# A change to a kernel

A Trainium2 kernel in raw Bass. Each change is traced through the code before it is run; then its result is given, and at the end why.

## The inputs

From the reference program:

~~~python
D_MODEL = 1024
BATCH = 1
SEQ = 256
DEPTH = 1
HEAD_DIM = 64
DA_HEADS = 8
DA_V_DIM = 2 * HEAD_DIM
NSA_HEADS = 16
NSA_GROUPS = 2
NSA_HPG = NSA_HEADS // NSA_GROUPS
CMP_BLOCK = 32
CMP_STRIDE = 16
CMP_HIDDEN = 256
SLC_BLOCK = 64
SLC_TOPN = 16
WIN = 512
Q_BLOCK = 128
SLC_Q_BLOCK = 64
D_FF = 2816
ROPE_THETA = 10000.0
EPS = 1e-6
NEG_INF = -1e30
FORCE_SCORE = 1e9
DA_QK_W = DA_HEADS * 2 * HEAD_DIM
DA_V_W = DA_HEADS * DA_V_DIM
NSA_Q_W = NSA_HEADS * HEAD_DIM
NSA_KV_W = NSA_GROUPS * HEAD_DIM
NSA_GATE_W = 3 * NSA_HEADS
IN_WIDTHS = (DA_QK_W, DA_QK_W, DA_V_W, NSA_Q_W) + (NSA_KV_W,) * 6 + (NSA_GATE_W, D_MODEL, D_MODEL)
D_IN = sum(IN_WIDTHS)
DEPTH_2 = 2
N_A_LAYERS = DEPTH_2 // 2
N_B_LAYERS = DEPTH_2 - N_A_LAYERS
CONV_WIDTH = 31
N_HEADS = 16
HEAD_DIM_2 = D_MODEL // N_HEADS
D_FF_2 = 4 * D_MODEL
D_PLE = 256
NEG_BIG = -1e30
_drawn_inputs = setup_inputs
def setup_inputs(seed=0):
    out = dict(first_inputs(seed))
    for name, value in second_inputs(seed + 1).items():
        if name != "x":
            out[name + "_2"] = value
    return out
def setup_inputs(seed=0):
    import zlib
    import numpy as np
    out = dict(_drawn_inputs(seed))
    spreads = {}
    factors = {'da_head_norm': 2.89,
     'cmp_pos': 3.552,
     'ffn2_norm': 3.022,
     'mix_norm_2': 3.41,
     'conv_b_pw1_2': 8.0,
     'conv_b_dw_2': 4.125,
     'conv_ln_g_2': 3.139,
     'conv_ln_b_2': 8.0,
     'conv_b_pw2_2': 2.698,
     'kv_norm_2': 5.931,
     'ple_norm_2': 8.0}
    for name, (base, spread) in spreads.items():
        noise = np.random.default_rng([zlib.crc32(name.encode()), seed]).standard_normal(out[name].shape)
        drawn = base * np.exp(spread * noise) if base else spread * noise
        out[name] = __import__('jax').numpy.asarray(drawn.astype(out[name].dtype))
    for name, factor in factors.items():
        out[name] = (out[name] * factor).astype(out[name].dtype)
    return out
~~~

## The kernel

This version passes the check below. Parts that the changes do not touch are left out, as marked.

~~~python
from contextlib import ExitStack
import numpy as np
import concourse.bass as bass
from concourse import mybir
F32 = mybir.dt.float32
F32R = mybir.dt.float32r
BF16 = mybir.dt.bfloat16
ALU = mybir.AluOpType
ACT = mybir.ActivationFunctionType
AX_X = mybir.AxisListType.X
P = 128
T = 256
TT = T // P
D = 1024
KD = D // P
F1 = 2816
F2 = 4096
CH = 512
# ... lines 19 to 21 left out
EPS = 1e-6
# ... lines 23 to 26 left out
QSCALE = 0.125
HEADS = 16
# ... lines 29 to 35 left out
def constants():
    f = np.float32
    parts, at, off = [], {}, 0
    def put(name, a):
        nonlocal off
        a = np.asarray(a, f).reshape(P, -1)
        at[name] = (off, a.shape[1])
        off += a.shape[1]
        parts.append(a)
    i = np.arange(P)
    put("ident", np.eye(P))
    tri = (i[:, None] <= i[None, :])
    put("inv_d", np.full((P, P), 1.0 / D))
    put("tri", np.concatenate([np.zeros((P, P)), tri, np.ones((P, P))], 1))
    inv = (1.0 / (f(10000.0) ** (np.arange(0, 64, 2, dtype=f) / f(64)))).astype(f)
    pos = (i[:, None] + P * np.arange(TT)[None, :]).astype(f)
    ang = (pos[:, :, None] * inv).astype(f)
    put("cos", np.concatenate([np.cos(ang), np.cos(ang)], 2))
    put("sin", np.concatenate([-np.sin(ang), np.sin(ang)], 2))
    n = np.arange(16)
# ... lines 56 to 65 stand in the diff
N_CONST = CONST_AT["causal"][0]
class Chunk:
    def __init__(self, cols, width, units, reader="dve"):
        self.cols, self.width, self.units, self.reader = cols, width, units, reader
        self.second = {}
def plan(W):
# ... lines 72 to 82 left out
        layers[name] = chunks
    def plain(w, n, k_units, width=CH, start=0, reader="dve"):
        v = kview(w)
        return [Chunk([(v, start + i * width)], width, k_units, reader) for i in range(n)]
    def dual(a, b, n, b0=0):
        return [Chunk([(kview(a), i * 256), (kview(b), b0 + i * 256)], 256, [4, 4]) for i in range(n)]
    layers, order, units = {}, [], []
# ... lines 90 to 122 left out
    for c in order:
        read[c.reader] += 1
        c.nth_read = read[c.reader]
    return layers, order, units
T_GROUPS = [("norm0", 4), ("ffn1_up", 11), ("norm1", 4), ("y_da", 4), ("y_ns", 4), ("m", 4), ("norm2", 4),
            ("ffn2_up", 11), ("norm3", 4), ("norm4", 4), ("up0", 16), ("norm5", 4), ("emb0", 1), ("norm6", 4),
            ("norm6q", 4), ("y_fox", 4), ("norm7", 4), ("up1", 16), ("norm8", 4), ("emb1", 1)]
T_AT = {}
_n = 0
for _name, _k in T_GROUPS:
# ... lines 133 to 139 stand in the diff
    A_AT[_name] = _n
    _n += _k
ACT_PARTS = {"ffn1_up": 0, "ffn2_up": 11, "pw1": 22, "up0": 26, "up1": 34}
class Steps:
    def __init__(self, eng, sem):
        self.eng, self.sem, self.n, self.loop = eng, sem, 0, 0
    def done(self, ins):
        ins.then_inc(self.sem, 1)
        self.n += 1
        self.eng.wait_ge(self.sem, self.n + self.loop)
def block_kernel(nc, W, consts, out):
    layers, order, units = plan(W)
    with ExitStack() as ctx:
        sb = lambda n, s, d=F32: ctx.enter_context(nc.sbuf_tensor(n, s, d))
        sem = lambda n: ctx.enter_context(nc.semaphore(n))
        def scoped(*specs):
            with ExitStack() as c:
                return [c.enter_context(nc.sbuf_tensor(n, sh, d)) for n, sh, d in specs]
# ... lines 158 to 171 left out
        sums = sb("sums", [P, 4])
        mean = sb("mean", [P, 4])
        rstd = sb("rstd", [P, 4])
        half = sb("half", [P, 32])
# ... lines 176 to 182 left out
        with ExitStack() as mix:
            msb = lambda n, sh, d=F32: mix.enter_context(nc.sbuf_tensor(n, sh, d))
# ... lines 185 to 188 left out
            qa = msb("qa", [P, TT, D])
            qr = msb("qr", [P, TT, D])
            kT = msb("kT", [P, KD, T])
            ksT = msb("ksT", [P, 2, T])
            kwT = msb("kwT", [P, 2, T])
            vs = msb("vs", [P, TT, P])
            vw = msb("vw", [P, TT, P])
            gl = msb("gl", [P, TT, 48])
# ... lines 197 to 203 stand in the diff
            cstat = msb("cstat", [P, 3, TT * HEADS])
# ... lines 205 to 223 stand in the diff
        probsT = xn
        rows_g = s[:].rearrange("p a b c -> p (a b c)")[:, 1024:1152]
        rows_w = s[:].rearrange("p a b c -> p (a b c)")[:, 0:1024]
        lam_in = s[:].rearrange("p a b c -> p (a b c)")[:, 1536:1792].rearrange("p (a d) -> p a d", a=4)
# ... lines 228 to 234 left out
        ps = ctx.enter_context(nc.psum_tensor("ps", [P, 8, CH], F32))
# ... lines 236 to 238 left out
        def const(name):
            o, w = CONST_AT[name]
            return cst[:, o:o + w]
        ident = const("ident")
        tri = const("tri")
        cos = const("cos").rearrange("p (t d) -> p t d", t=TT)
        sin = const("sin").rearrange("p (t d) -> p t d", t=TT)
        cmask = const("cmask").rearrange("p (t n) -> p t n", t=TT)
        cvalid = const("cvalid").rearrange("p (t n) -> p t n", t=TT)
# ... lines 248 to 252 left out
        read_dve = sem("read_dve")
# ... lines 254 to 258 left out
        t_lo = sem("t_lo")
        aux_tr = sem("aux_tr")
        aux_cp = sem("aux_cp")
# ... lines 262 to 298 left out
        conv_dve = sem("conv_dve")
        conv_pool = sem("conv_pool")
        mean_done = sem("mean_done")
        centred = sem("centred")
# ... lines 303 to 308 stand in the diff
        cT_lo = sem("cT_lo")
        emb_in = sem("emb_in")
        bf_in = sem("bf_in")
        f_abs = sem("f_abs")
        f_exp = sem("f_exp")
        f_ln = sem("f_ln")
        lf_ready = sem("lf_ready")
        zero_ready = sem("zero_ready")
        bias_rows = sem("bias_rows")
# ... lines 318 to 376 left out
        ATT = {"da": 0, "ns": 8, "fox": 24}
# ... lines 378 to 383 left out
        def _(pool):
            g = nc.gpsimd
            steps = Steps(pool, pool_step)
            for k in range(RING):
                g.memset(half[:, k:k + 1], -0.5).then_inc(lo_ready, 1)
            for k in range(RING):
                g.memset(half[:, RING + k:RING + k + 1], -0.5).then_inc(unit_used, 1)
            for k in range(2):
                g.memset(half[:, 8 + k:9 + k], -0.5).then_inc(read_dve, 1)
                g.memset(half[:, 10 + k:11 + k], -0.5).then_inc(read_act, 1)
                g.memset(half[:, 12 + k:13 + k], -0.5).then_inc(t_lo, 1)
            steps.done(g.memset(half[:, 14:32], -0.5))
            def rsqrt(n, name):
# ... lines 397 to 400 left out
                g.tensor_tensor(out=rstd[:, 0:2], in0=mean[:, 0:2], in1=half[:, 0:2], op=ALU.pow).then_inc(rstd_ready, 1)
            rsqrt(NORM["norm0"], "norm0")
            pool.wait_ge(read_dve, 2 + layers["ffn1_down"][1].nth_read)
            w2 = W["cmp_w2"][0]
            for d_ in range(2):
                pool.dma_start(w2k[:, :, d_, :], w2[0].rearrange("(k p) d -> p k d", p=P)).then_inc(w2_in, 16)
# ... lines 407 to 419 left out
            g.tensor_tensor(out=cstat[:, 2, 0:16], in0=cstat[:, 1, 0:16], in1=half[:, 0:16], op=ALU.pow).then_inc(y_rstd, 1)
            rsqrt(NORM["norm2"], "norm2")
            pool.wait_ge(read_dve, 2 + layers["out"][1].nth_read)
            pool.dma_start(fin_gain, W["final_norm"].rearrange("(a d) -> a d", a=1).partition_broadcast(P)).then_inc(fin_in, 16)
            pool.wait_ge(read_dve, 2 + layers["ffn2_down"][1].nth_read)
            pool.dma_start(b_pw1[:], W["conv_b_pw1_2"].partition_broadcast(P)).then_inc(conv_in, 16)
            pool.dma_start(b_pw2[:], W["conv_b_pw2_2"].partition_broadcast(P)).then_inc(conv_in, 16)
            g.memset(ubuf[:, :, 0:TAPS - 1], 0.0).then_inc(zero_ready, 1)
            rsqrt(NORM["fin0"], "fin0")
            rsqrt(NORM["norm3"], "norm3")
            for ct in POOL_TILES:
                pool.wait_ge(aux_cp, A_AT["glu"] + ct // 2 + 1)
                steps.done(g.tensor_scalar(conv[:, ct], ubuf[:, ct, 0:T], taps[:, ct, 0:1],
                                           gcol[:, GAIN["conv_b_dw_2"], ct:ct + 1], ALU.mult, ALU.add))
                for k in range(1, TAPS):
                    steps.done(g.tensor_scalar(sq[:, ct], ubuf[:, ct, k:k + T], taps[:, ct, k:k + 1], 0.0,
                                               ALU.mult, ALU.add))
                    last = g.tensor_tensor(out=conv[:, ct], in0=conv[:, ct], in1=sq[:, ct], op=ALU.add)
                    if k < TAPS - 1:
# ... lines 439 to 454 stand in the diff
            rsqrt(NORM["norm7"], "norm7")
            pool.wait_ge(read_dve, 2 + layers["down1"][1].nth_read)
            pool.dma_start(emb[:], W["p_2"][1].rearrange("b (t p) d -> p (b t) d", p=P)).then_inc(emb_in, 16)
            rsqrt(NORM["norm8"], "norm8")
            rsqrt(NORM["fin1"], "fin1")
        @block.scalar
        def _(act):
# ... lines 462 to 530 left out
            def up(name, func, w):
# ... lines 532 to 547 left out
                def lag(j, i=None):
                    for q in range(groups):
                        t = T_AT[name] + j * groups + q
                        at = (j * groups + q) * 512
# ... lines 552 to 595 left out
            a.activation(gates[:], gl[:], ACT.Sigmoid).then_inc(gates_ready, 1)
            for v, c in enumerate(layers["cmp"]):
                split_next(c)
                chunk_done(c)
                a.activation(g1[0:30, v, :], ps[0:30, 2 * (c.index % 2), 0:256], ACT.Gelu_apprx_tanh).then_inc(read_act, 1)
            act.wait_ge(cmp_sub, 1)
            a.activation(sc[:], sc[:], ACT.Exp).then_inc(cmp_exp, 1)
# ... lines 603 to 631 left out
            for j, c in enumerate(layers["pw1"]):
                split_next(c)
                act.wait_ge(read_dve, 2 + c.nth_read)
# ... lines 635 to 648 left out
            for q in range(KD // 2):
                act.wait_ge(centred, q + 1)
                a.activation(sq[:, 2 * q:2 * q + 2], conv[:, 2 * q:2 * q + 2], ACT.Square).then_inc(squared, 1)
            def silu(ct):
                if ct % 2 == 0:
                    act.wait_ge(normed, ct // 2 + 1)
# ... lines 655 to 663 left out
            def ffn_ple(i, n_b, n_c, gain_c):
                up(f"up{i}", ACT.Relu, 512)
                residual(f"down{i}", n_b, f"ple_norm_2.{i}")
                act.wait_ge(tr_done, T_AT[f"emb{i}"] + 1)
# ... lines 668 to 679 left out
            a.activation(fz[:, 2], fz[:, 1], ACT.Exp).then_inc(f_exp, 1)
            act.wait_ge(f_exp, 1)
            a.activation(fz[:, 3], fz[:, 2], ACT.Ln, bias=1.0).then_inc(f_ln, 1)
            chunk_done(layers["f"][0])
            hi_groups("norm6q", hT_hi, "mix_norm_2.1")
# ... lines 685 to 691 left out
        def _(dve):
            v = nc.vector
            steps = Steps(dve, dve_step)
# ... lines 695 to 708 left out
            def lo_groups(name, hi, lo, gain=None, groups=range(4)):
                for j in groups:
# ... lines 711 to 718 left out
                    ins.then_inc(t_lo, 1)
            def norm(name, gain, h):
# ... lines 721 to 726 left out
                v.tensor_tensor_reduce(out=xn[:, 0, 0:CH], in0=x[:, 0, h * CH:(h + 1) * CH],
                                       in1=x[:, 0, h * CH:(h + 1) * CH], scale=1.0, scalar=0.0, op0=ALU.mult,
                                       op1=ALU.add, accum_out=sums[:, 2 * h:2 * h + 1]).then_inc(sum_dve, 1)
# ... lines 730 to 739 left out
            def up(name, w, off):
# ... lines 741 to 747 left out
                def one(j, i=None):
# ... lines 749 to 756 left out
                    ins.then_inc(read_dve, 1)
                    if j > 0:
                        lag(j - 1, i)
                def lag(j, i=None):
                    for q in range(groups):
                        t = T_AT[name] + j * groups + q
                        at = (j * groups + q) * 512
# ... lines 764 to 766 left out
                        v.tensor_tensor(lo[:, sl], psT[:, t % 2, :], hi[:, sl].bitcast(F32),
                                        ALU.subtract).then_inc(t_lo, 1)
# ... lines 769 to 775 left out
            def residual(name, scale, norm_name, gain):
                for h, c in enumerate(layers[name]):
# ... lines 778 to 784 left out
                    ins.then_inc(read_dve, 1)
# ... lines 786 to 797 left out
            def aux(name, j=0):
                n = A_AT[name] + j
                dve.wait_ge(aux_tr, n + 1)
                return psT[:, n % 4, :]
            def copied(ins):
                ins.then_inc(aux_cp, 1)
            def copy_groups(name, first, dst, scale):
                for j in range(4):
                    b = aux(name, first + j)
                    copied(v.tensor_scalar(dst[:, 2 * j:2 * j + 2, :], b.rearrange("p (k t) -> p k t", k=2), scale,
                                           None, ALU.mult))
# ... lines 809 to 815 left out
            v.tensor_reduce(lam[:, 0:2], lam_in[:, 0:4:2, :], AX_X, ALU.add).then_inc(lam_sum, 1)
# ... lines 817 to 822 left out
            copied(v.tensor_copy(pos[:].rearrange("p k j -> p (k j)"), aux("const", 3)[:, 0:32]))
            dve.wait_ge(aux_cp, 4)
# ... lines 825 to 828 left out
            v.tensor_scalar(lam[:, 4:5], lam[:, 5:6], -LAM_INIT, None, ALU.add).then_inc(consts_ready, 1)
# ... lines 830 to 841 left out
            before = steps.n
            with dve.Fori(0, 2) as i:
                steps.loop = i * 4
                for j, c in enumerate(in_a[0:2]):
# ... lines 846 to 850 left out
                    ins.then_inc(read_dve, 1)
            assert steps.n - before == 4
            steps.n, steps.loop = before + 8, 0
            for j, c in enumerate(in_a[4:8]):
# ... lines 855 to 860 left out
                ins.then_inc(read_dve, 1)
                if j >= 2:
                    dve.wait_ge(read_dve, 2 + c.nth_read)
# ... lines 864 to 869 left out
            for t in range(TT):
# ... lines 871 to 875 left out
                if t == TT - 1:
                    ins.then_inc(read_dve, 1)
                    dve.wait_ge(read_dve, 2 + c.nth_read)
# ... lines 879 to 886 left out
            for t in range(TT):
# ... lines 888 to 890 left out
                if t == TT - 1:
                    ins.then_inc(read_dve, 1)
                    dve.wait_ge(read_dve, 2 + c.nth_read)
# ... lines 894 to 908 left out
            dve.wait_ge(aux_cp, A_AT["raw_cmp"] + 2)
            for k in range(2):
                for g_ in range(2):
                    src = cin[k][:, g_, :].rearrange("p (n j) -> p j n", j=8)
                    for jh in range(2):
                        ins = v.tensor_tensor(blk_full[:, k, 8 * jh:8 * jh + 8, 15 * g_:15 * g_ + 15],
                                              src[:, :, jh:jh + 15],
                                              pos[:, k, 8 * jh:8 * jh + 8].unsqueeze(2).broadcast_to([P, 8, 15]), ALU.add)
            steps.done(ins)
            steps.done(v.tensor_copy(blocks_hi[:], blk_full))
            v.tensor_tensor(blocks_lo[:], blk_full, blocks_hi[:].bitcast(F32), ALU.subtract).then_inc(blocks_ready, 1)
            copy_groups("q_cmp", 0, kT, QSCALE)
            for c in layers["cmp"]:
                split_next(c)
# ... lines 923 to 928 stand in the diff
                v.tensor_copy(g1k[:, kt, :, 0:15], bh[:, 0, kt, :].rearrange("p (g n) -> p g n", g=2))
                for g_ in range(2):
# ... lines 931 to 950 stand in the diff
            dve.wait_ge(cmp_exp, 1)
# ... lines 952 to 972 stand in the diff
            copy_groups("qk_da", 0, qaT, QSCALE)
            copy_groups("qk_da", 4, kT, 1.0)
            def attention(kind, o_out):
                n = ATT_STEPS[kind]
                total = TT * n
                def info(q):
                    tok = q // n
                    return ATT[kind] + q, tok, q % n, P * (tok + 1)
                def maxima(q):
                    st, tok, _, w = info(q)
# ... lines 983 to 986 left out
                def scale(q):
                    st, tok, h, w = info(q)
# ... lines 989 to 1011 left out
                def copy_t(q):
                    st, tok, h, w = info(q)
# ... lines 1014 to 1017 left out
                    v.tensor_copy(probsT[:, st % 2, 0:blocks * P],
                                  ps[:, 6:8, :].rearrange("p a b -> p (a b)")[:, 0:blocks * P]).then_inc(probsT_ready, 1)
                def read_o(tok, b):
                    st = ATT[kind] + tok * n + (b + 1) * n // 2
                    dve.wait_ge(pv_done, st)
                    o_out(tok, b, st % 8).then_inc(o_read, 1)
                for q in range(total + 4):
# ... lines 1025 to 1030 left out
                    done = q - 3
# ... lines 1032 to 1042 left out
            copy_groups("q_ns", 0, qaT, QSCALE)
# ... lines 1044 to 1048 left out
            v.tensor_reduce(cstat[:, 0, 0:16], sqv.rearrange("p (h e) -> p h e", e=P), AX_X, ALU.add).then_inc(y_sum, 1)
            dve.wait_ge(y_rstd, 1)
            yh = yv.rearrange("p (h e) -> p h e", e=P)
            v.tensor_tensor(yh, yh, cstat[:, 2, 0:16].unsqueeze(2).broadcast_to([P, 16, P]), ALU.mult).then_inc(xn_ready, 2)
# ... lines 1053 to 1056 left out
            def merged(name, first, at):
                for n, c in enumerate(layers[name]):
# ... lines 1059 to 1067 left out
                    ins.then_inc(read_dve, 1)
                    if not first:
                        dve.wait_ge(read_dve, 2 + c.nth_read)
# ... lines 1071 to 1086 left out
            dve.wait_ge(zero_ready, 1)
# ... lines 1088 to 1092 left out
            def convolve(n):
                for ct, k in todo[:n]:
# ... lines 1095 to 1099 left out
                    else:
                        dve.wait_ge(aux_cp, A_AT["glu"] + ct // 2 + 1)
# ... lines 1102 to 1110 left out
            for j, c in enumerate(chunks):
# ... lines 1112 to 1118 left out
                ins.then_inc(read_dve, 1)
# ... lines 1120 to 1132 left out
            for q in range(KD // 2):
                cp = conv[:, 2 * q:2 * q + 2]
                v.tensor_tensor(cp, cp, ps[:, 2, 0:T].unsqueeze(1).broadcast_to([P, 2, T]),
                                ALU.subtract).then_inc(centred, 1)
            for t in range(TT):
                ins = v.tensor_tensor(x[:, t, :], x[:, t, :], b_pw2[:], ALU.add)
# ... lines 1139 to 1150 stand in the diff
            residual("pw2", 1.0, "norm4", "ffn_norm_2.0")
            def ffn_ple(i, n_b, n_c, gain_c):
                up(f"up{i}", 512, 0)
                residual(f"down{i}", 1.0, n_b, f"ple_norm_2.{i}")
                dve.wait_ge(t_hi, T_AT[f"emb{i}"] + 1)
                v.tensor_tensor(eT_lo[:].rearrange("p k t -> p (k t)"), psT[:, 0, :],
                                eT_hi[:].rearrange("p k t -> p (k t)").bitcast(F32), ALU.subtract).then_inc(t_lo, 1)
                for j, c in enumerate(layers[f"ple{i}"]):
# ... lines 1159 to 1163 left out
                    dve.wait_ge(read_act, 2 + layers[f"ple{i}"][j - 1].nth_read)
# ... lines 1165 to 1168 left out
                    ins.then_inc(read_dve, 1)
                    dve.wait_ge(read_dve, 2 + c.nth_read)
# ... lines 1171 to 1176 left out
            for j, c in enumerate(layers["kv"]):
# ... lines 1178 to 1183 left out
                ins.then_inc(read_dve, 1)
# ... lines 1185 to 1188 left out
            for t in range(TT):
                ins = v.scalar_tensor_tensor(out=fz[:, 0, t], in0=bank(c, t)[:, 0:HEADS], scalar=rstd[:, t:t + 1],
                                             in1=b_f[:], op0=ALU.mult, op1=ALU.add)
            ins.then_inc(read_dve, 1)
            dve.wait_ge(read_dve, 2 + c.nth_read)
            steps.done(v.tensor_scalar(fz[:, 1], fz[:, 0], -1.0, None, ALU.mult))
            v.tensor_tensor(fz[:, 1], fz[:, 1], fz[:, 0], ALU.min).then_inc(f_abs, 1)
# ... lines 1196 to 1223 stand in the diff
                                       ps[:, 4 + b, :].rearrange("p (h e) -> p h e", e=64),
                                       rowinv[:, s0:s0 + 2, :].rearrange("p s m -> p (s m)").unsqueeze(2)
                                       .broadcast_to([P, 8, 64]), ALU.mult)
            attention("fox", o_fox)
            dve.wait_ge(o_read, 12)
            v.tensor_copy(weight[:, 0, 1:2], qf[:, 0, 0:1]).then_inc(xn_ready, 1)
# ... lines 1230 to 1234 left out
        def _(pe):
            t_ = nc.tensor
            def products(c, lhs_hi, lhs_lo, i=None, per=0, need=None, rows=P, tiles=TT, before=None):
                k_ = 0 if i is None else per * i
                w = width(c)
                n_k = sum(c.units)
                k0 = 0
                for q, nk in enumerate(c.units):
                    u = c.u0 + q
                    if before and before[0] == q:
                        before[1]()
                    pe.wait_ge(lo_ready, RING + u + 1 + k_)
                    hi, lo = (unit_view(x_, u % RING, nk, w) for x_ in (w_hi, w_lo))
                    for k in range(nk):
                        kt = k0 + k
                        if need and kt % 2 == 0:
                            need(kt)
                        for t in range(tiles):
                            o = ps[0:rows, 2 * (c.index % 2) + t, 0:w]
                            ah, al = lhs_hi(kt, t), lhs_lo(kt, t)
                            t_.matmul(o, ah, hi[:, k, :], start=(kt == 0), stop=False)
                            t_.matmul(o, ah, lo[:, k, :], start=False, stop=False)
                            ins = t_.matmul(o, al, hi[:, k, :], start=False, stop=(kt == n_k - 1))
                    ins.then_inc(unit_used, 1)
                    k0 += nk
            def banks_free(c):
                if c.index >= 2:
                    b = order[c.index - 2]
                    pe.wait_ge({"dve": read_dve, "act": read_act}[b.reader], 2 + b.nth_read)
            def tokens(t, hi):
                return lambda kt, tok: t[:, kt, tok * P:(tok + 1) * P]
            h_hi, h_lo = tokens(hT_hi, 1), tokens(hT_lo, 0)
            g_hi, g_lo = tokens(gT_hi, 1), tokens(gT_lo, 0)
            y_hi, y_lo = tokens(yT_hi, 1), tokens(yT_lo, 0)
            def need_groups(name):
                return lambda kt: pe.wait_ge(t_lo, 2 + T_AT[name] + kt // 2 + 1)
            def transposes(name, src, src_count):
                if src_count:
                    pe.wait_ge(xn_ready, src_count)
                if T_AT[name]:
                    pe.wait_ge(t_lo, 2 + T_AT[name])
# ... lines 1276 to 1282 left out
            def norm_t(name, h):
                if h == 0 and T_AT[name]:
                    pe.wait_ge(t_lo, 2 + T_AT[name])
# ... lines 1286 to 1293 left out
            def plain(name, lhs_hi, lhs_lo, need, norm_in=None, norm_out=None):
                for j, c in enumerate(layers[name]):
                    banks_free(c)
                    before = None
                    if j == 0 and norm_in:
                        before = (1, lambda: norm_t(norm_in, 1))
                    if j == len(layers[name]) - 1 and norm_out:
                        before = (len(c.units) - (1 if len(c.units) < 4 else 2), lambda: norm_t(norm_out, 0))
                    products(c, lhs_hi, lhs_lo, need=need if j == 0 else None, before=before)
            def paired(name, lhs_hi, lhs_lo, need=None, norm_in=None):
# ... lines 1304 to 1313 left out
                with pe.Fori(0, len(chunks) // 2) as i:
                    for j, c in enumerate(chunks[0:2]):
                        pe.wait_ge(free, c.nth_read + i * 2)
                        products(c, lhs_hi, lhs_lo, i, 4)
            def up(name, w, norm_name):
# ... lines 1319 to 1322 left out
                def tr(j, i=None):
                    c = chunks[j]
                    k_ = 0 if i is None else 2 * i
                    pe.wait_ge(read_dve, 2 + c.nth_read + k_)
                    for q in range(groups):
                        t0 = T_AT[name] + j * groups + q
                        pe.wait_ge(t_lo, t0 + 1 + k_ * groups)
# ... lines 1330 to 1334 left out
                need = need_groups(norm_name)
# ... lines 1336 to 1338 left out
                def one(j, i=None):
                    c = chunks[j]
                    pe.wait_ge(read_dve, c.nth_read + (0 if i is None else 2 * i))
# ... lines 1342 to 1349 left out
            def down(name, up_name, norm_out):
                need = lambda kt: pe.wait_ge(t_lo, 2 + T_AT[up_name] + kt // 2 + 1)
                plain(name, g_hi, g_lo, need, norm_out=norm_out)
            def aux_bank(name, j=0):
                n = A_AT[name] + j
                if n >= 4:
                    pe.wait_ge(aux_cp, n - 3)
                return psT[:, n % 4, :]
            def aux_groups(name, first, src):
                for j in range(4):
                    b = aux_bank(name, first + j)
                    for k in range(2):
                        for t in range(TT):
                            ins = t_.transpose(b[:, (k * TT + t) * P:(k * TT + t + 1) * P], src(2 * j + k, t), ident)
                    ins.then_inc(aux_tr, 1)
# ... lines 1365 to 1367 left out
            t_.transpose(aux_bank("const")[:, 0:n_g], rows_g[0:n_g, :], ident[0:n_g, 0:n_g]).then_inc(aux_tr, 1)
            for h in range(2):
# ... lines 1370 to 1373 left out
                ins.then_inc(aux_tr, 1)
# ... lines 1375 to 1377 left out
            ins.then_inc(aux_tr, 1)
            pe.wait_ge(aux_cp, 4)
# ... lines 1380 to 1385 left out
            for k in range(2):
# ... lines 1387 to 1391 left out
                ins.then_inc(aux_tr, 1)
            for k in range(2):
# ... lines 1394 to 1398 left out
                ins.then_inc(aux_tr, 1)
# ... lines 1400 to 1405 left out
            pe.wait_ge(read_act, 2 + layers["cmp"][1].nth_read)
# ... lines 1407 to 1411 left out
            ins.then_inc(aux_tr, 1)
            pe.wait_ge(aux_cp, A_AT["hidden_cmp"] + 1)
            pe.wait_ge(w2_in, 48)
            b = aux_bank("kc")
            for kt in range(2):
                ins = t_.matmul(b[:, 0:32], w2k[:, kt].rearrange("p u d -> p (u d)"),
                                g1k[:, kt].rearrange("p g n -> p (g n)"), start=(kt == 0), stop=(kt == 1))
            ins.then_inc(aux_tr, 1)
            b = aux_bank("vc")
            for g_ in range(2):
                for kt in range(2):
                    ins = t_.matmul(b[:, g_ * 64:(g_ + 1) * 64], g1v[:, kt, g_].rearrange("p u n -> p (u n)"),
                                    w2v[:, kt], start=(kt == 0), stop=(kt == 1))
# ... lines 1425 to 1436 stand in the diff
                b = aux_bank("p_cmp", t)
                for q in range(4):
                    ins = t_.transpose(b[:, q * P:(q + 1) * P], pc[:, t, 4 * q:4 * q + 4, :].rearrange("p h n -> p (h n)"),
                                       ident)
                ins.then_inc(aux_tr, 1)
            aux_groups("qk_da", 0, lambda kt, t: mixbuf[:, kt // 4, t, (kt % 4) * P:(kt % 4 + 1) * P])
            aux_groups("qk_da", 4, lambda kt, t: mixbuf[:, 2 + kt // 4, t, (kt % 4) * P:(kt % 4 + 1) * P])
            def attention(kind, q_op, k_op, v_op, o_at):
                n = ATT_STEPS[kind]
                total = TT * n
# ... lines 1447 to 1452 stand in the diff
                        for m in range(2):
# ... lines 1454 to 1460 stand in the diff
                            ins = t_.matmul(o, identb[:], causalb[:, 2 * P - w:2 * P], start=False, stop=True)
                    ins.then_inc(scores_done, 1)
                def turn(q):
                    st, tok = ATT[kind] + q, q // n
# ... lines 1465 to 1467 left out
                    maps = 2 if kind == "da" else 4
# ... lines 1469 to 1478 left out
                def pv(q):
                    st, tok, h = ATT[kind] + q, q // n, q % n
# ... lines 1481 to 1486 left out
                    if fresh and kind == "ns":
                        for quad in range(2):
                            t_.matmul(ps[:, 4 + bank, quad * 256:(quad + 1) * 256], pcT[:, tok, 2 * bank + quad, :],
                                      vcb[:, bank].rearrange("p j d -> p (j d)"), start=(quad == 0), stop=False,
                                      skip_group_check=True)
                        fresh = False
                    maps = 2 if kind == "da" else 4
                    for m in range(maps):
                        for kb in range(tok + 1):
                            r = m * (tok + 1) + kb
                            rhs = v_op(h, m, kb)
                            at = o_at(h, m)
# ... lines 1499 to 1510 left out
            pe.wait_ge(aux_cp, A_AT["qk_da"] + 8)
# ... lines 1512 to 1516 left out
            aux_groups("q_ns", 0, lambda kt, t: qr[:, t, kt * P:(kt + 1) * P])
            pe.wait_ge(aux_cp, A_AT["q_ns"] + 4)
# ... lines 1519 to 1534 left out
            def turn_glu(j):
# ... lines 1536 to 1542 left out
                ins.then_inc(aux_tr, 1)
# ... lines 1544 to 1548 left out
            pe.wait_ge(zero_ready, 1)
            for n, ct in enumerate(PE_TILES):
                pe.wait_ge(aux_cp, A_AT["glu"] + ct // 2 + 1)
# ... lines 1552 to 1560 left out
                     (conv_act, 2, 7), (conv_dve, 3, 4), (conv_dve, 4, 5)]
            for n, (sem_, count, ct) in enumerate(ready):
                pe.wait_ge(sem_, count)
                ins = t_.matmul(ps[:, 2, 0:T], const("inv_d"), conv[:, ct], start=(n == 0), stop=(n == KD - 1))
            ins.then_inc(mean_done, 1)
# ... lines 1566 to 1573 stand in the diff
                down(f"down{i}", f"up{i}", n_b)
                t0 = T_AT[f"emb{i}"]
                def turn_embedding():
                    pe.wait_ge(emb_in, 16 * (i + 1))
                    pe.wait_ge(t_lo, 2 + t0)
                    for k in range(2):
                        for t in range(TT):
                            ins = t_.transpose(psT[:, 0, (k * TT + t) * P:(k * TT + t + 1) * P],
# ... lines 1582 to 1584 left out
                for j, c in enumerate(layers[f"ple{i}"]):
                    banks_free(c)
                    if c.reader == "act":
                        if j == 0:
                            before = (1, lambda: norm_t(n_b, 1))
                        else:
                            before = (1, lambda: norm_t(n_c, 0)) if n_c else None
                        products(c, h_hi, h_lo, need=need_groups(n_b) if j == 0 else None, before=before)
                        if j == 0:
                            turn_embedding()
                    else:
                        products(c, e_hi, e_lo, need=lambda kt: pe.wait_ge(t_lo, 2 + t0 + 1))
            ffn_ple(0, "norm4", "norm5", "norm6")
# ... lines 1598 to 1614 stand in the diff
                      lambda h, m: ((4 * h + 2 * (m % 2) + m // 2) % 8) * 64)
            transposes("y_fox", lambda t: qf[:, t, :], SRC["y_fox"])
            plain("o", h_hi, h_lo, need_groups("y_fox"), norm_out="norm7")
            ffn_ple(1, "norm7", "norm8", None)
_INS = ["x", "ffn1_norm", "ffn1_w1", "ffn1_w3", "ffn1_w2", "mix_norm", "w_in", "da_lambda", "da_head_norm",
# ... lines 1620 to 1642 left out
~~~

## The check

Each version is built for the chip and then run in the instruction-level simulator with its race detector on. The run must end, and the outputs must be finite and agree with the reference within bounds. A version can fail by a data race, a semaphore race, a deadlock, NaN or inf, wrong values, a read of memory that it has not written, or a refusal by the build. The simulator fills memory that was never written with NaN and refuses most reads of bytes that still belong to an earlier tile.

## Change 1, to the kernel above

~~~diff
--- before.py
+++ after.py
@@ -56,10 +56,8 @@
     valid = (n[None, None, :] * 16 + 31 <= pos[:, :, None]) & (n < N_CMP)
     put("cmask", np.where(valid, 0.0, NEG))
     put("cvalid", valid)
-    put("onehot_c", (i[:, None] - 16 == n[None, :]))
+    put("onehot_c", (i[:, None] - 32 == n[None, :]))
     put("onehot_1", (i[:, None] == n[None, :]))
-    put("left_scale", (i < 16))
-    put("left_shift", np.where((i >= 16) & (i < 32), -1.0, 0.0))
     put("causal", np.where(i[None, :] <= i[:, None], 0.0, NEG))
     return np.concatenate(parts, 1), at
 CONST_AT = constants()[1]
@@ -133,7 +131,7 @@
     T_AT[_name] = _n
     _n += _k
 A_GROUPS = [("const", 4), ("raw_cmp", 2), ("kk", 2), ("q_cmp", 4), ("hidden_cmp", 1), ("kc", 1), ("vc", 1), ("s_cmp", 1),
-            ("p_cmp", 2), ("qk_da", 8), ("q_ns", 4), ("glu", 4), ("qk_fox", 8), ("cum", 1)]
+            ("p_cmp", 2), ("qk_da", 8), ("q_ns", 4), ("glu", 4), ("cum", 1), ("k_fox", 4), ("q_fox", 4)]
 A_AT = {}
 _n = 0
 for _name, _k in A_GROUPS:
@@ -197,7 +195,7 @@
             gates = msb("gates", [P, TT, 48])
             w2k = msb("w2k", [P, 2, 2, 64])
             w2v = msb("w2v", [P, 2, 64])
-            kcT = msb("kcT", [P, 2, 16])
+            kcT = msb("kcT", [P, 2, 2, 16])
             vcb = msb("vcb", [P, 2, 4, 64])
             g1k = msb("g1k", [P, 2, 2, 16])
             g1v = msb("g1v", [P, 2, 2, 4, 32])
@@ -205,19 +203,19 @@
             pcT = msb("pcT", [P, TT, 4, P])
         ubuf, conv, sq, b_pw1, stat, b_pw2, diag_w = scoped(
             ("ubuf", [P, KD, TAPS - 1 + T], F32), ("conv", [P, KD, T], F32), ("sq", [P, KD, T], F32),
-            ("b_pw1", [P, 2 * D], F32), ("stat", [P, 2, T], F32), ("b_pw2", [P, D], F32),
+            ("b_pw1", [P, 2 * D], F32), ("stat", [P, 2, TT], F32), ("b_pw2", [P, D], F32),
             ("diag_w", [P, TAPS, P], F32))
         qf, kf, vf, qT, kTf, bias_r, bias_l, cum, fz, lfd, b_f = scoped(
             ("qf", [P, TT, D], F32), ("kf", [P, TT, D], F32), ("vf", [P, TT, D], F32), ("qT", [P, KD, T], F32),
-            ("kTf", [P, KD, T], F32), ("bias_r", [P, HEADS, T], F32), ("bias_l", [P, T], F32), ("cum", [32, T], F32),
-            ("fz", [P, 4, TT, HEADS], F32), ("lfd", [P, TT, 2, HEADS], F32), ("b_f", [P, HEADS], F32))
+            ("kTf", [P, KD, T], F32), ("bias_r", [P, HEADS, T], F32), ("bias_l", [P, T], F32), ("cum", [48, T], F32),
+            ("fz", [P, 4, TT, HEADS], F32), ("lfd", [P, TT, 3, HEADS], F32), ("b_f", [P, HEADS], F32))
         emb, eT_hi, eT_lo = scoped(("emb", [P, TT, 256], F32), ("eT_hi", [P, 2, T], F32R), ("eT_lo", [P, 2, T], F32R))
         qaT = qa[:].rearrange("p a b -> p (a b)").rearrange("p (k t) -> p k t", t=T)
         diag = kT[:].rearrange("p a b -> p (a b)").rearrange("p (i m q) -> p i m q", i=4, m=4)
         y_mix = mixbuf[:].rearrange("p a b c -> p (a b c)").rearrange("p (i t n) -> p i t n", i=2, t=TT)
         blk_full = s[:].rearrange("p a b c -> p (a b c)")[:, 0:960].rearrange("p (v j r) -> p v j r", v=2, j=16)
         g1 = s[:].rearrange("p a b c -> p (a b c)")[:, 1024:1536].rearrange("p (v n) -> p v n", v=2)
-        sc = s[:].rearrange("p a b c -> p (a b c)")[:, 0:512].rearrange("p (t b h n) -> p t b h n", t=TT, b=2, h=8)
+        sc = s[:].rearrange("p a b c -> p (a b c)")[:, 0:512].rearrange("p (t h n) -> p t h n", t=TT, h=HEADS)
         pc = xn[:].rearrange("p a b -> p (a b)")[:, 0:1024].rearrange("p (t h n) -> p t h n", t=TT, h=HEADS)
         kvd = xn[:].rearrange("p t (v g u d) -> p t v g u d", v=4, g=2, u=2)
         probs = s[:].rearrange("p a b c -> p a (b c)")
@@ -303,6 +301,7 @@
         squared = sem("squared")
         var_done = sem("var_done")
         std_ready = sem("std_ready")
+        std_spread = sem("std_spread")
         normed = sem("normed")
         silu_done = sem("silu_done")
         cT_hi = sem("cT_hi")
@@ -439,16 +438,20 @@
                         steps.done(last)
                 last.then_inc(conv_pool, 1)
             pool.wait_ge(std_ready, 1)
-            g.tensor_tensor(out=stat[:, 1, :], in0=stat[:, 0, :], in1=half[:, 0:1].broadcast_to([P, T]),
-                            op=ALU.pow).then_inc(std_ready, 1)
+            steps.done(g.tensor_tensor(out=stat[:, 1, :], in0=stat[:, 0, :], in1=half[:, 0:2], op=ALU.pow))
+            g.tensor_tensor(out=diag_w[:, 0:2, :], in0=ident.unsqueeze(1).broadcast_to([P, TT, P]),
+                            in1=stat[:, 1, :].unsqueeze(2).broadcast_to([P, TT, P]), op=ALU.mult).then_inc(std_ready, 1)
             rsqrt(NORM["norm4"], "norm4")
             pool.wait_ge(read_dve, 2 + layers["down0"][1].nth_read)
             pool.dma_start(emb[:], W["p_2"][0].rearrange("b (t p) d -> p (b t) d", p=P)).then_inc(emb_in, 16)
             rsqrt(NORM["norm5"], "norm5")
             pool.wait_ge(x_half, 4)
             pool.dma_start(b_f[:], W["b_f_2"].rearrange("(a d) -> a d", a=1).partition_broadcast(P)).then_inc(bf_in, 16)
-            g.memset(bias_r[:], 0.0).then_inc(zero_ready, 1)
-            g.memset(bias_l[:], 0.0).then_inc(zero_ready, 1)
+            steps.done(g.memset(bias_r[:], 0.0))
+            steps.done(g.memset(bias_l[:], 0.0))
+            steps.done(g.memset(bias_l[32:48], -1.0))
+            g.tensor_copy(bias_r[0:16], const("onehot_1")[0:16].unsqueeze(2).broadcast_to([16, HEADS, T])).then_inc(zero_ready, 1)
+            pool.wait_ge(zero_ready, 2)
             rsqrt(NORM["norm6"], "norm6")
             pool.wait_ge(read_dve, 2 + layers["o"][1].nth_read)
             pool.dma_start(fin_gain, W["final_norm_2"].rearrange("(a d) -> a d", a=1).partition_broadcast(P)).then_inc(fin_in, 16)
@@ -923,6 +926,7 @@
             b = aux("hidden_cmp")
             v.memset(g1k[:], 0.0)
             v.memset(g1v[:], 0.0)
+            v.memset(kcT[:], 0.0)
             steps.done(v.memset(vcb[:], 0.0))
             bh = b[:, 0:128].rearrange("p (v k r) -> p v k r", v=2, k=2)[:, :, :, 0:30]
             for kt in range(2):
@@ -931,20 +935,21 @@
                     ins = v.tensor_copy(g1v[:, kt, g_, :, 0:15],
                                         bh[:, 1, kt, 15 * g_:15 * g_ + 15].unsqueeze(1).broadcast_to([P, 4, 15]))
             copied(ins)
-            copied(v.tensor_copy(kcT[:], aux("kc")[:, 0:32].rearrange("p (g n) -> p g n", g=2)))
+            b = aux("kc")[:, 0:32].rearrange("p (g n) -> p g n", g=2)
+            for h in range(2):
+                ins = v.tensor_copy(kcT[64 * h:64 * h + 64, :, h, :], b[64 * h:64 * h + 64])
+            copied(ins)
             b = aux("vc")[:, 0:128].rearrange("p (g d) -> p g d", g=2)
             for j in range(4):
                 ins = v.tensor_copy(vcb[32 * j:32 * j + 32, :, j, :], b[32 * j:32 * j + 32])
             copied(ins)
-            for h in range(2):
-                if h == 0:
-                    aux("s_cmp")
-                for t in range(TT):
-                    ins = v.tensor_tensor(sc[:, t, h], ps[:, h, t * 128:(t + 1) * 128].rearrange("p (h n) -> p h n", h=8),
-                                          cmask[:, t, :].unsqueeze(1).broadcast_to([P, 8, 16]), ALU.add)
+            b = aux("s_cmp")
+            for t in range(TT):
+                ins = v.tensor_tensor(sc[:, t], ps[:, 0, t * 256:(t + 1) * 256].rearrange("p (h n) -> p h n", h=HEADS),
+                                      cmask[:, t, :].unsqueeze(1).broadcast_to([P, HEADS, 16]), ALU.add)
             copied(ins)
             dve.wait_ge(aux_cp, A_AT["s_cmp"] + 1)
-            scf = sc.rearrange("p t b h n -> p (t b h) n")
+            scf = sc.rearrange("p t h n -> p (t h) n")
             steps.done(v.tensor_reduce(cstat[:, 0, :], scf, AX_X, ALU.max))
             v.tensor_tensor(scf, scf, cstat[:, 0, :].unsqueeze(2).broadcast_to([P, 32, 16]), ALU.subtract).then_inc(cmp_sub, 1)
             v.memset(pc, 0.0)
@@ -952,21 +957,15 @@
             steps.done(v.tensor_reduce(cstat[:, 0, :], scf, AX_X, ALU.add))
             steps.done(v.reciprocal(cstat[:, 1, :], cstat[:, 0, :]))
             dve.wait_ge(gates_ready, 1)
-            cw = cstat[:, 2, :].rearrange("p (t b h) -> p t b h", t=TT, b=2)
-            ci = cstat[:, 1, :].rearrange("p (t b h) -> p t b h", t=TT, b=2)
-            gv = gates[:].rearrange("p t (h b r) -> p t b h r", b=2, r=3)
+            steps.done(v.tensor_tensor(cstat[:, 2, :].rearrange("p (t h) -> p t h", t=TT),
+                                       cstat[:, 1, :].rearrange("p (t h) -> p t h", t=TT),
+                                       gates[:].rearrange("p t (h r) -> p t h r", r=3)[:, :, :, 0], ALU.mult))
             for t in range(TT):
-                ins = v.tensor_tensor(cw[:, t], ci[:, t], gv[:, t, :, :, 0], ALU.mult)
+                ins = v.tensor_tensor(sc[:, t], sc[:, t], cvalid[:, t, :].unsqueeze(1).broadcast_to([P, HEADS, 16]), ALU.mult)
             steps.done(ins)
             for t in range(TT):
-                for h in range(2):
-                    ins = v.tensor_tensor(sc[:, t, h], sc[:, t, h],
-                                          cvalid[:, t, :].unsqueeze(1).broadcast_to([P, 8, 16]), ALU.mult)
-            steps.done(ins)
-            for t in range(TT):
-                for h in range(2):
-                    ins = v.tensor_tensor(pc[:, t, h:HEADS:2, 0:16], sc[:, t, h],
-                                          cw[:, t, h].unsqueeze(2).broadcast_to([P, 8, 16]), ALU.mult)
+                ins = v.tensor_tensor(pc[:, t, :, 0:16], sc[:, t], cstat[:, 2, t * HEADS:(t + 1) * HEADS].unsqueeze(2)
+                                      .broadcast_to([P, HEADS, 16]), ALU.mult)
             ins.then_inc(cmp_p, 1)
             for j in range(2):
                 copied(v.tensor_copy(pcT[:, j].rearrange("p q t -> p (q t)"), aux("p_cmp", j)))
@@ -1139,12 +1138,12 @@
             ins.then_inc(dve_step, 1)
             steps.n += 1
             dve.wait_ge(var_done, 1)
-            v.tensor_scalar(stat[:, 0, :], ps[:, 3, 0:T], EPS, None, ALU.add).then_inc(std_ready, 1)
-            dve.wait_ge(std_ready, 2)
+            v.tensor_scalar(stat[:, 0, :], ps[:, 3, 0:TT], EPS, None, ALU.add).then_inc(std_ready, 1)
+            dve.wait_ge(std_spread, 1)
             dve.wait_ge(dve_step, steps.n)
             for q in range(KD // 2):
                 cp = conv[:, 2 * q:2 * q + 2]
-                v.tensor_tensor(cp, cp, stat[:, 1, :].unsqueeze(1).broadcast_to([P, 2, T]), ALU.mult).then_inc(normed, 1)
+                v.tensor_tensor(cp, cp, ps[:, 2, 0:T].unsqueeze(1).broadcast_to([P, 2, T]), ALU.mult).then_inc(normed, 1)
             for ct in range(KD):
                 dve.wait_ge(cT_hi, ct + 1)
                 v.tensor_tensor(hT_lo[:, ct, :], conv[:, ct], hT_hi[:, ct, :].bitcast(F32), ALU.subtract).then_inc(cT_lo, 1)
@@ -1196,28 +1195,28 @@
             steps.done(v.tensor_scalar(fz[:, 0], fz[:, 0], 0.0, None, ALU.min))
             lo_groups("norm6q", hT_hi, hT_lo, "mix_norm_2.1")
             dve.wait_ge(f_ln, 1)
-            for d_ in range(2):
+            for d_ in range(3):
                 ins = v.tensor_tensor(lfd[:, :, d_, :], fz[:, 0], fz[:, 3], ALU.subtract)
             ins.then_inc(lf_ready, 1)
             for n, c in enumerate(layers["q"]):
                 split_next(c)
+                if n == 1:
+                    copied(v.tensor_copy(cum[:], aux("cum")[0:48, 0:T]))
+                    copy_groups("k_fox", 0, kTf, 1.0)
+                    dve.wait_ge(aux_cp, A_AT["cum"] + 1)
+                    dve.wait_ge(zero_ready, 2)
+                    v.tensor_copy(bias_l[0:16, :], cum[0:16, :])
+                    for h in range(4):
+                        v.tensor_tensor(bias_r[32:48, 4 * h:4 * h + 4], cum[32:48, :].unsqueeze(1).broadcast_to([16, 4, T]),
+                                        const("onehot_c")[32:48, 4 * h:4 * h + 4].unsqueeze(2).broadcast_to([16, 4, T]),
+                                        ALU.mult).then_inc(bias_rows, 1)
                 chunk_done(c)
                 for t in range(TT):
                     ins = v.tensor_scalar(qf[:, t, n * CH:(n + 1) * CH], bank(c, t), rstd[:, t:t + 1], None, ALU.mult)
                 ins.then_inc(read_dve, 1)
             dve.wait_ge(read_dve, 2 + layers["q"][1].nth_read)
             v.tensor_copy(weight[:, 0, 1:2], qf[:, 0, 0:1]).then_inc(kv_ready, 1)
-            copy_groups("qk_fox", 0, qT, QSCALE)
-            copy_groups("qk_fox", 4, kTf, 1.0)
-            copied(v.tensor_copy(cum[:], aux("cum")[0:32, 0:T]))
-            dve.wait_ge(aux_cp, A_AT["cum"] + 1)
-            dve.wait_ge(zero_ready, 3)
-            v.tensor_scalar(bias_l[0:32, :], cum[:], const("left_scale")[0:32], const("left_shift")[0:32],
-                            ALU.mult, ALU.add)
-            steps.done(v.tensor_tensor(bias_r[0:32], cum[:].unsqueeze(1).broadcast_to([32, HEADS, T]),
-                                       const("onehot_c")[0:32].unsqueeze(2).broadcast_to([32, HEADS, T]), ALU.mult))
-            v.tensor_tensor(bias_r[0:32], bias_r[0:32],
-                            const("onehot_1")[0:32].unsqueeze(2).broadcast_to([32, HEADS, T]), ALU.add).then_inc(bias_rows, 1)
+            copy_groups("q_fox", 0, qT, QSCALE)
             def o_fox(tok, b, st):
                 s0 = (tok * 4 + 2 * b) % 8
                 return v.tensor_tensor(qf[:, tok, b * CH:(b + 1) * CH].rearrange("p (h e) -> p h e", e=64),
@@ -1425,12 +1424,11 @@
             ins.then_inc(aux_tr, 1)
             pe.wait_ge(aux_cp, A_AT["vc"] + 1)
             pe.wait_ge(read_act, 2 + layers["cmp"][1].nth_read)
-            for h in range(2):
-                for t in range(TT):
-                    for hp in range(8):
-                        at = (t * 8 + hp) * 16
-                        ins = t_.matmul(ps[:, h, at:at + 16], kT[64 * h:64 * h + 64, hp, t * P:(t + 1) * P],
-                                        kcT[64 * h:64 * h + 64, hp // 4, :], start=True, stop=True)
+            for t in range(TT):
+                for hp in range(8):
+                    at = (t * 8 + hp) * 32
+                    ins = t_.matmul(ps[:, 0, at:at + 32], kT[:, hp, t * P:(t + 1) * P],
+                                    kcT[:, hp // 4].rearrange("p u n -> p (u n)"), start=True, stop=True)
             ins.then_inc(aux_tr, 1)
             pe.wait_ge(cmp_p, 1)
             for t in range(TT):
@@ -1447,6 +1445,8 @@
                 def scores(q):
                     st, tok, h = ATT[kind] + q, q // n, q % n
                     w = P * (tok + 1)
+                    if kind == "fox" and q < n:
+                        pe.wait_ge(bias_rows, h + 1)
                     if q >= 2:
                         pe.wait_ge(exp_done, st - 1)
                     for b in range(2):
@@ -1454,7 +1454,7 @@
                             o = ps[:, 2 * (st % 2) + b, m * w:(m + 1) * w]
                             first = True
                             if kind == "fox":
-                                t_.matmul(o, bias_l[:, tok * P:(tok + 1) * P], bias_r[:, 4 * h + 2 * m + b, 0:w],
+                                t_.matmul(o, bias_l[0:48, tok * P:(tok + 1) * P], bias_r[0:48, 4 * h + 2 * m + b, 0:w],
                                           start=True, stop=False)
                                 first = False
                             t_.matmul(o, q_op(h, b, m, tok), k_op(h, b, m, w), start=first, stop=False)
@@ -1566,8 +1566,15 @@
             for q in range(KD // 2):
                 pe.wait_ge(squared, q + 1)
                 for ct in (2 * q, 2 * q + 1):
-                    ins = t_.matmul(ps[:, 3, 0:T], const("inv_d"), sq[:, ct], start=(ct == 0), stop=(ct == KD - 1))
+                    for t in range(TT):
+                        ins = t_.matmul(ps[:, 3, t:t + 1], sq[:, ct, t * P:(t + 1) * P], const("inv_d")[:, 0:1],
+                                        start=(ct == 0 and t == 0), stop=(ct == KD - 1 and t == TT - 1),
+                                        skip_group_check=True)
             ins.then_inc(var_done, 1)
+            pe.wait_ge(std_ready, 2)
+            for t in range(TT):
+                ins = t_.matmul(ps[:, 2, t * P:(t + 1) * P], tri[:, 2 * P:3 * P], diag_w[:, t, :], start=True, stop=True)
+            ins.then_inc(std_spread, 1)
             plain("pw2", h_hi, h_lo, lambda kt: pe.wait_ge(cT_lo, kt + 2), norm_out="norm4")
             def ffn_ple(i, n_a, n_b, n_c):
                 up(f"up{i}", 512, n_a)
@@ -1598,17 +1605,22 @@
             plain("kv", h_hi, h_lo, need_groups("norm6"), norm_in="norm6")
             plain("f", h_hi, h_lo, None)
             transposes("norm6q", lambda t: x[:, t, :], 0)
-            plain("q", h_hi, h_lo, need_groups("norm6q"))
+            def cumulate_and_turn_k():
+                pe.wait_ge(lf_ready, 1)
+                pe.wait_ge(t_lo, 2 + T_AT["norm6q"] + 4)
+                b = aux_bank("cum")
+                t_.matmul(b[0:48, 0:T], lfd[:, 0].rearrange("p u h -> p (u h)"), tri[:, P:3 * P], start=True, stop=False)
+                t_.matmul(b[0:48, 0:T], lfd[:, 1].rearrange("p u h -> p (u h)"), tri[:, 0:2 * P], start=False,
+                          stop=True).then_inc(aux_tr, 1)
+                pe.wait_ge(read_dve, 2 + layers["kv"][1].nth_read)
+                aux_groups("k_fox", 0, lambda kt, t: kf[:, t, kt * P:(kt + 1) * P])
+            for j, c in enumerate(layers["q"]):
+                banks_free(c)
+                products(c, h_hi, h_lo, need=need_groups("norm6q") if j == 0 else None,
+                         before=(0, cumulate_and_turn_k) if j == 1 else None)
             pe.wait_ge(kv_ready, 2)
-            pe.wait_ge(t_lo, 2 + T_AT["norm6q"] + 4)
-            aux_groups("qk_fox", 0, lambda kt, t: qf[:, t, kt * P:(kt + 1) * P])
-            aux_groups("qk_fox", 4, lambda kt, t: kf[:, t, kt * P:(kt + 1) * P])
-            pe.wait_ge(lf_ready, 1)
-            b = aux_bank("cum")
-            t_.matmul(b[0:32, 0:T], lfd[:, 0].rearrange("p u h -> p (u h)"), tri[:, P:3 * P], start=True, stop=False)
-            t_.matmul(b[0:32, 0:T], lfd[:, 1].rearrange("p u h -> p (u h)"), tri[:, 0:2 * P], start=False,
-                      stop=True).then_inc(aux_tr, 1)
-            pe.wait_ge(bias_rows, 1)
+            aux_groups("q_fox", 0, lambda kt, t: qf[:, t, kt * P:(kt + 1) * P])
+            pe.wait_ge(aux_cp, A_AT["q_fox"] + 4)
             attention("fox", lambda h, b, m, tok: qT[64 * b:64 * b + 64, 2 * h + m, tok * P:(tok + 1) * P],
                       lambda h, b, m, w: kTf[64 * b:64 * b + 64, 2 * h + m, 0:w],
                       lambda h, m, kb: vf[:, kb, (4 * h + 2 * (m % 2) + m // 2) * 64:(4 * h + 2 * (m % 2) + m // 2 + 1) * 64],
~~~

### Trace

1. The diff, hunk by hunk.
 - Constants: `onehot_c` moves to rows 32..47, and `left_scale` and `left_shift` go.
 - `A_GROUPS`: `cum` 34, `k_fox` 35..38 and `q_fox` 39..42 replace `qk_fox` 34..41 and `cum` 42.
 - Buffers: `kcT` gains a dimension (128 to 256 bytes), `stat` shrinks to [P,2,2], `cum` becomes 48 rows, `lfd` gains a third copy, and `sc` is in natural head order.
 - New semaphore `std_spread`.
 - Pool: pow on [P,2], then `diag_w[:, 0:2]`; new fills of `bias_r` and `bias_l`; `zero_ready` ends at 2.
 - DVE: `kcT` memset and half copies, compressed softmax, conv norm from PSUM bank 2, cum and k_fox copies inside the q loop.
 - PE: compressed scores in bank 0 with N=32, variance in two columns of bank 3, rstd spread into bank 2, cum and K transposes inside q chunk 1, per-step `bias_rows` wait, bias matmul operands cut to `[0:48]`.

2. `kcT` contents. Are the zero blocks written before PE reads them? `v.memset(kcT[:], 0.0)` precedes `steps.done(v.memset(vcb[:], 0.0))`, a completion wait on a later DVE instruction; that queue is strict FIFO. The copies then write `kcT[0:64, :, 0, :]` and `kcT[64:128, :, 1, :]`. The `w2k` stationary operand has the d axis twice (`u d`), so both output halves hold kc. PE waits `aux_cp` >= `A_AT["vc"] + 1` = 15, which follows the kc copies. Closed.

3. Compressed scores. For t=0, hp=0, at=0; t=0, hp=7, at=224; t=1, hp=7, at=480, ending at 512: one bank exactly. Rows 0..63 of `kT[:, hp]` are head 2hp and rows 64..127 head 2hp+1. The block-diagonal rhs gives columns 0..15 and 16..31 for those heads, so the order is (t, head, n). `hp // 4` is the group of 8 heads. The DVE read `ps[:, 0, t*256:(t+1)*256]` with 16 heads agrees. Each matmul has start and stop, and nothing accumulates across them. PE waits `cmp_p` before going on, so bank 0 is read by then.

4. Softmax tail. Gate index is 3h+r in natural head order, matching `"p t (h r) -> p t h r"`. The old `(h b r)` head was 2h+b, and the old write `pc[:, t, h:HEADS:2]` restored natural order; the new write is direct. `cstat[:, 2]` is waited on through `steps.done` before use, and so is `sc` times `cvalid`. The `pc` memset precedes several waited steps. Consistent.

5. Variance. Output [token, 1] is sq^T times a column of 1/1024, summed over ct. Does column 1 lose or inherit anything, with start only at ct=0, t=0? The Trainium skill's PSUM page says `first_mm` clears the bits of the whole bank in the written quadrants (all four here), and a later matmul overwrites where the bit is clear. Column 1 is therefore overwritten at ct=0 and added to afterwards; column 0 keeps its bit. The stop comes on the last matmul, and `skip_group_check=True` covers the interleaving. DVE reads after `var_done`.

6. Rstd spread. Pool waits `std_ready` >= 1 (DVE), computes pow into `stat[:, 1, :]` with a completion wait, then forms `diag_w[:, 0:2, :]` = ident times rstd, raising `std_ready` to 2. Could PE still be reading `diag_w` for the convolution? Those matmuls precede the one raising `var_done`, and PE completes matmuls in order; the chain var_done, DVE, `std_ready` orders Pool. `half[:, 0:2]` is filled at the start. PE waits 2, which needs both increments, and writes ones^T times diag: every row holds rstd per token. `tri[:, 2*P:3*P]` is the ones block.

7. Bank 2. Old contents are the mean, read for `centred`. PE has passed `squared` >= 4, which follows `centred` >= 4. Could pw2 products overwrite bank 2 or 3 while DVE multiplies by `ps[:, 2, 0:T]`? The first chunk waits `cT_lo` >= 2 at kt=0, and every `cT_lo` increment stands after all four `normed` multiplies on the FIFO DVE queue. Closed. The multiply has a single PSUM input.

8. Scoped aliasing. `stat` loses 2032 bytes, moving `b_pw2` and `diag_w` down. They overlap mix buffers and `gT_lo`, all dead after the FFN2 reads awaited before the `b_pw2` DMA. The fox scope keeps its offsets through `fz`; only `b_f` moves by 128 bytes. The writer of `diag_w` for the convolution is left out, but the overlap pattern stays among dead data.

9. Bias operands. Pool memsets `bias_r`, `bias_l`, then `bias_l[32:48]` = -1, each awaited, and copies onehot into `bias_r[0:16]`, raising `zero_ready` from 1 to 2. DVE waits 2, writes `bias_l[0:16]` from `cum`, and rows 32..47 of `bias_r` as cum times onehot. Rows 16..31 are zero on both sides. The sum is cum_i - cum_j, as before. K=48 covers exactly written rows. Start partitions 0 and 32 agree between inputs. The 48-row `cum` comes from three copies in `lfd`, rows 16u+h. All three are written before `lf_ready`.

10. `bias_rows` rises to 4. PE waits h+1 for q < n; step h reads heads 4h..4h+3, the slice written by increment h+1. `bias_l` precedes the first increment. Pool's rows reach PE through `zero_ready`, DVE and `bias_rows`. Second-token steps come later and need no wait.

11. Aux banks. cum n=34 uses psT bank 2 and waits `aux_cp` 31; k_fox uses 3, 0, 1, 2 and waits 32, 33, 34, 35; q_fox waits 36..39. Before any of them PE waits `t_lo` >= 2+T_AT["norm6q"]+4, so the norm6q groups in psT banks 0 to 3 are drained. DVE's order is cum, k_fox, q_fox, the same as PE's. Attention starts after `aux_cp` >= 43, so banks 4..7 are free.

12. Can the q loop deadlock? PE in q1, before its first unit, needs `aux_cp` 35 for n=38, and DVE gives it only after `split_next(q1)`. If that split needed a ring slot held by q1's own units, both would wait for ever. The body of `split_next` is left out. What prints: `products(c, lhs_hi, lhs_lo, i, 4)` takes 4 units per chunk pair, thus 2 per 8-k-tile chunk there, and `half` columns RING+k stay below 8, suggesting RING=4. The next chunk would then reuse q0's slots, which PE has freed. No cycle appears on that reading. `lf_ready` is raised before the q loop, and kv chunk 1 was read long before.

13. K source. PE waits `read_dve` >= 2+kv[1].nth_read rather than `kv_ready`. The kv loop increments `read_dve` per chunk, and columns of `kf` fill in two chunks of 512; the destination lines are left out, but D/CH=2 fits. `qf` still waits `kv_ready` 2.

14. Weighing. No printed line shows a fault. The riskiest new access is the PE write and DVE read of bank 2 around pw2, closed by the `cT_lo` wait; the riskiest wait is the cum copy behind `split_next`, which rests on the ring depth. The forecast is a pass, with deadlock as the leading alternative.

Verdict before the run: it passes the check (chance of passing: 83 in 100).

### Result

The version failed with a data race.

~~~text
PsumBankConflict: PSUM bank conflict (core 0): PE WRITE(ps) and the earlier PE WRITE(ps) both use PSUM bank 1, partitions 0-31, and nothing orders them: the earlier instruction is PE instruction #5194 and engine PE is only synchronized with PE instructions through #5187. PSUM collision: two Tensor Engine matmuls from different row tiles (stationary operands at SBUF partitions 0 and 64, tiling mode 64x128) write the same PSUM bank quadrant (partitions 0-127 and 0-127) without ordering. The PE array runs different row tiles of one tiling mode concurrently; on trn2 this is NRT error 1004 (PSUM_COLLISION) at 4 or more fp32 columns per matmul and silently wrong sums at 1-2 columns.
Prior Instruction I-9299 :  PE Matmult out=[dt.float32@ps_set+512:[[4096, 128], [1, 128]]] in=[dt.float32@bias_r_set+256:[[4096, 48], [1, 128]], dt.float32@bias_l_set:[[256, 48], [1, 128]]] start_tensor_calc=True stop_tensor_calc=False tile_size=(64, 128) tile_position=(0, 0) 
Current Instruction I-9300 :  PE Matmult out=[dt.float32@ps_set+512:[[4096, 128], [1, 128]]] in=[dt.float32@kTf_set+131072:[[2048, 64], [1, 128]], dt.float32@qT_set+131072:[[2048, 64], [1, 128]]] start_tensor_calc=False stop_tensor_calc=False tile_size=(64, 128) tile_position=(64, 0) 
~~~

## Trying a fix

The message names two PE writes to PSUM bank 1. The prior one, I-9299, is the bias matmul: `bias_r` and `bias_l` with 48 rows, tile size (64, 128), position (0, 0). The current one, I-9300, multiplies `kTf` by `qT` on 64 rows from partition 64, position (64, 0). This is `scores` at h=0, m=0, b=1: `bias_r` offset 256 is index 1. Queue order does not order different row tiles of one tiling mode. Change 1 cut both operands to `[0:48]`, so the bias matmul shrank from the full-row mode to the 64-row mode. A repair can take it out of that mode. Restoring all 128 rows does so without a wait; Pool's full memsets leave rows 48..127 zero in both operands. The changed compressed scores, variance, spread and `cum` matmuls contract 128 rows.

~~~diff
--- before.py
+++ after.py
@@ -1455,5 +1455,5 @@
                             first = True
                             if kind == "fox":
-                                t_.matmul(o, bias_l[0:48, tok * P:(tok + 1) * P], bias_r[0:48, 4 * h + 2 * m + b, 0:w],
+                                t_.matmul(o, bias_l[:, tok * P:(tok + 1) * P], bias_r[:, 4 * h + 2 * m + b, 0:w],
                                           start=True, stop=False)
                                 first = False
~~~

The full-row bias matmul again precedes each 64-row product, as in the passing kernel, and the `identb` matmul behind it also takes full rows. Rows 48..127 are zero on both sides, so sums stay the same. Their Pool writes reach PE through `zero_ready`, the DVE wait and `bias_rows`. No count or space changes. The remaining risk is a later fault in the fox steps or a wrong value that the stop at the first b=1 product hid. Chance of passing: 91 in 100.

The patched version passed the check.

The run confirms that full rows in the bias matmul remove the reported conflict and that no later fault or wrong value stood behind it in the check; the patched version was not run on a chip. The patch cures the fault. It gives up only the 48-row narrowing of the bias operands.

## Why change 1 failed

The Trainium skill's PSUM page gives the rule, as the message does: different row tiles of one tiling mode may not write one bank × quadrant together. At 4 or more columns per matmul the chip raises error 1004, so the fault is a real one on the chip too.

Before the change these lines were protected by their row count. The bias matmul took all 128 rows, a full-array tile rather than another row tile of the 64-row mode.

The trace in hindsight. Step 9 went wrong. It said "K=48 covers exactly written rows" and "Start partitions 0 and 32 agree between inputs", so it checked only the contents of the rows and where the inputs start. It did not ask whether the row count affects how the matmul may overlap its neighbour, and it never placed the matmul beside `t_.matmul(o, q_op(h, b, m, tok), k_op(h, b, m, w), start=first, stop=False)`.

The printed fox `q_op` starts at `64 * b`, and both matmuls write the same `o`. The PSUM page's warning on row tiles decides the rest. Two nearby lines point the same way: `o` puts each b in its own bank, and the removed compressed scores used `ps[:, h, at:at + 16]` for operands at `64 * h`.

The in-order completion of matmuls that step 6 relies on does not remove this hazard, because row tiles of one mode overlap while they run. Step 14's "No printed line shows a fault" overlooked the `bias_l[0:48, ...]` line and the fox `q_op`, which are both printed. It ranked bank 2 and the q-loop wait above a place that it had not examined.

To carry over. When a change narrows the contraction rows of a matmul, work out its row tile and compare it with each neighbouring matmul that writes the same PSUM bank × quadrant. Going from full rows to 64 or fewer can put it in the same tiling mode as a neighbour at partition 64, even inside one accumulation group.
